# Transformer layer with two attention groups, rotary positions and gated feed-forward block

A Trainium2 kernel in raw Bass, and a series of changes to it. Each change is traced through the code, then its result is given.

The kernel streams all weights in units through a ring of four slots: the sync engine loads `stage`, the scalar engine makes `w_hi`, the vector engine makes `w_lo`, and the tensor engine multiplies and raises `s_used` once per unit. Four quads of 24 units project queries, keys and values for four heads each; 32 output-projection units, 16 feed-forward iterations and 16 down iterations follow. The attention of one quad's heads is interleaved with the units of the next quad, or with the output projection for the last one: scores go to `S_BANK`, while transposed probabilities, head outputs and sums of squares share `O_BANK`. Each unit's `high_part` and `low_part` wait until the unit four earlier has been used, and counted semaphores order every other handover between engines.

## The inputs

The reference program's inputs, by name, type and shape:

~~~text
x: float32 [1, 256, 2048]
positions: int32 [1, 256]
attn_pre_g: float32 [1, 2048]
w_qkv: float32 [1, 2048, 6144]
moba_out_g: float32 [1, 1024]
dil_out_g: float32 [1, 1024]
w_o: float32 [1, 2048, 2048]
attn_post_g: float32 [1, 2048]
ffn_pre_g: float32 [1, 2048]
w_gate: float32 [1, 2048, 8192]
w_up: float32 [1, 2048, 8192]
conv_w: float32 [1, 3, 8192]
conv_b: float32 [1, 8192]
w_down: float32 [1, 8192, 2048]
ffn_post_g: float32 [1, 2048]
~~~

## The kernel

This version passes the check below. Parts that the changes do not touch are left out, as marked.

~~~python
from contextlib import ExitStack
import concourse.bass as bass
from concourse import mybir
ALU = mybir.AluOpType
ACT = mybir.ActivationFunctionType
AX_X = mybir.AxisListType.X
F32 = mybir.dt.float32
F32R = mybir.dt.float32r
I32 = mybir.dt.int32
P = 128
SEQ = 256
D = 2048
DFF = 4 * D
DH = 128
HEADS = D // DH
GROUP_HEADS = HEADS // 2
GROUP_W = GROUP_HEADS * DH
TT = SEQ // P
KT = D // P
FT = DFF // P
CHUNK = 512
CT = CHUNK // P
QUADS = HEADS // CT
CHUNKS_PER_GROUP = GROUP_W // CHUNK
UNIT = 1024
RING = 4
CHUNK_UNITS = KT // 2
QUAD_UNITS = 3 * CHUNK_UNITS
OUT_CHUNKS = D // CHUNK
O_START = QUADS * QUAD_UNITS
O_UNITS = OUT_CHUNKS * CHUNK_UNITS
F_START = O_START + O_UNITS
F_ITERS = DFF // CHUNK
F_UNITS = 2 * CHUNK_UNITS
D_START = F_START + F_ITERS * F_UNITS
D_UNITS = 8
D_ITERS = FT // 4
KEYS = 3 * P
SCALE = float(DH) ** -0.5
EPS = 1e-6
ROT = DH // 4
NEG = -1e30
TWO_PI_PARTS = (6.28125, 2029 / 2.0 ** 20, 3.019915981956753e-07)
ROUND_MAGIC = 12582912.0
PI = 3.1415925
def wait_from(eng, sem, value):
    if not isinstance(value, int) or value > 0:
        eng.wait_ge(sem, value)
class Chain:
    def __init__(self, eng, sem):
        self.eng, self.sem, self.base, self.n = eng, sem, 0, 0
    def link(self, ins):
        ins.then_inc(self.sem, 1)
        self.n += 1
    def settle(self):
        self.eng.wait_ge(self.sem, self.base + self.n)
    def mark(self):
        return self.n
    def enter(self, i, first, per_step):
        self.entry = self.base + self.n
        self.base = (i - first) * per_step + self.entry
        self.per_step, self.n = per_step, 0
    def leave(self, steps):
        assert self.n == self.per_step, (self.n, self.per_step)
        self.base, self.n = self.entry + steps * self.per_step, 0
def layer_kernel(nc, x, positions, attn_pre_g, w_qkv, moba_dil_g, w_o, attn_post_g, ffn_pre_g,
                 w_gate, w_up, conv, w_down, ffn_post_g, identity, score_mask, key_count,
                 rope_cols, out):
    with ExitStack() as ctx:
        def sb(name, shape, dt=F32):
            return ctx.enter_context(nc.sbuf_tensor(name, shape, dt))
        def sem(name):
            return ctx.enter_context(nc.semaphore(name))
# ... lines 74 to 102 left out
        KIB = 1024
        ARENA = 81 * KIB
        arena = sb("arena", [P, ARENA // 4])
        arena_at = nc.sbuf_base - ARENA
        plan = {"at": 0}
        def place(name, shape, dt=F32, at=None):
            if at is not None:
                plan["at"] = at
            size = 4
            for n in shape[1:]:
                size *= n
            t = nc.alloc_sbuf_tensor_at(name, shape, dt, offset=arena_at + plan["at"])
            plan["at"] += size
            assert plan["at"] <= ARENA, (name, plan["at"])
            return t
# ... lines 118 to 122 left out
        V = place("V", [P, TT, CHUNK])
# ... lines 124 to 149 left out
        psum = ctx.enter_context(nc.psum_tensor("psum", [P, 8 * CHUNK], F32))
        bank = [psum[:, b * CHUNK:(b + 1) * CHUNK] for b in range(8)]
        Q_BANK, K_BANK, V_BANK, S_BANK, O_BANK = 0, 2, 4, 6, 7
        GATE_BANKS, UP_BANKS = (0, 1, 4, 5), (2, 3, 6, 7)
        SSQ_COL = KEYS
# ... lines 155 to 219 left out
        ATTEND_AT = (0, 4, 8, 12)
        ATTEND_TAIL = (0, 3, 6, 9)
        TAIL_UNITS = 12
        TAIL_END = TAIL_UNITS + RING - 1
        def q_done(i):
            return i * QUAD_UNITS + CHUNK_UNITS
        def k_done(i):
            return i * QUAD_UNITS + 2 * CHUNK_UNITS
        def v_done(i):
            return i * QUAD_UNITS + 3 * CHUNK_UNITS
        def y_done(c):
            return O_START + o_last[c] + 1
        def gate_done(i):
            return i * F_UNITS + (F_START + CHUNK_UNITS)
        def up_done(i):
            return i * F_UNITS + (F_START + F_UNITS)
        DOWN_DONE = D_START + D_ITERS * D_UNITS
# ... lines 237 to 246 left out
            def load(rnd, s, src, parts):
                wait_from(sp, s_lo, 4 * rnd + s - 3)
                dst = stage[s][:, :].rearrange("p (a n) -> p a n", a=parts)
                sp.dma_start(dst, src).then_inc(s_stage[s], 16)
# ... lines 251 to 254 left out
            def load_quad(i):
                for part in range(3):
                    col = (i // CHUNKS_PER_GROUP) * (3 * GROUP_W) + part * GROUP_W \
                        + (i % CHUNKS_PER_GROUP) * CHUNK
                    for kp in range(CHUNK_UNITS):
                        n = part * CHUNK_UNITS + kp
                        load(i * (QUAD_UNITS // RING) + n // RING, n % RING,
                             qkv_rows[:, 2 * kp:2 * kp + 2, bass.ds(col, CHUNK)], 2)
            def load_constants():
                sp.dma_start(cols[:, KT:2 * KT], ffn_pre_g).then_inc(s_const, 16)
                sp.dma_start(cols[:, 2 * KT:3 * KT], moba_dil_g).then_inc(s_const, 16)
                sp.dma_start(conv_c[:, :, :], conv).then_inc(s_const, 16)
                sp.dma_start(mask_t[:, :, :], score_mask.rearrange("g p k -> p g k")).then_inc(s_const, 16)
                sp.dma_start(count_t[:, :, :], key_count.rearrange("g p k -> p g k")).then_inc(s_const, 16)
                sp.dma_start(post_g[:, :], attn_post_g.to_broadcast((P, D))).then_inc(s_gain, 16)
                sp.dma_start(ffn_g[:, :], ffn_post_g.to_broadcast((P, D))).then_inc(s_gain, 16)
# ... lines 271 to 295 left out
        def _(act):
# ... lines 297 to 300 left out
            def high_part(rnd, s):
                act.wait_ge(s_stage[s], 16 * (rnd + 1))
                wait_from(act, s_used, 4 * rnd + s - 3)
                nc.scalar.copy(w_hi[s][:, :], stage[s][:, :]).then_inc(s_hi, 1)
            def residual_high(b, done, gain):
                act.wait_ge(s_xT, done + b + 1)
                for kk in range(2):
                    k = 2 * b + kk
                    nc.scalar.activation(hT_hi[:, k, :], bank[UP_BANKS[b % 4]][:, kk * SEQ:(kk + 1) * SEQ],
                                         ACT.Copy, scale=cols[:, gain + k:gain + k + 1]).then_inc(s_hT_hi, 1)
            def residual_sumsq(t):
                nc.scalar.activation(trash[:, t, :], resid[:, t, :], ACT.Square,
                                     accum_out=sumsq[:, t:t + 1]).then_inc(s_sumsq, 1)
            def attend(i, n, at, lag):
                for h in range(CT):
                    g = i * CT + (h - CT)
                    if n == at[h] + 4:
                        act.wait_ge(s_max, g + 1)
                        for t, (a, b) in enumerate(((0, P), (P, KEYS))):
                            nc.scalar.activation(exps[:, a:b], masked[:, a:b], ACT.Exp, scale=SCALE,
                                                 bias=neg_max[:, t:t + 1]).then_inc(s_exp, 1)
                    if n == at[h] + 6 + lag:
                        act.wait_ge(s_pT, g + 1)
                        nc.scalar.copy(pT[:, :], bank[O_BANK][:, 0:KEYS]).then_inc(s_pT_out, 1)
                    if n == at[h] + 7 + lag:
                        act.wait_ge(s_pv, g + 1)
                        nc.scalar.copy(oT[:, bass.ds(g, 1), :],
                                       bank[O_BANK][:, 0:SEQ]).then_inc(s_o_out, 1)
                        nc.scalar.activation(o_sq[:, :], bank[O_BANK][:, 0:SEQ],
                                             ACT.Square).then_inc(s_o_out, 1)
            def v_rows(i):
                act.wait_ge(s_used, v_done(i))
                for t in range(TT):
                    nc.scalar.activation(V[:, t, :], bank[V_BANK + t][:, :], ACT.Copy,
                                         scale=rms_row[:, t:t + 1]).then_inc(s_v_out, 1)
            def mix_high(half):
                act.wait_ge(s_mix, (half + 1) * CT)
                nc.scalar.copy(mixT_hi[:, half * CT:(half + 1) * CT, :],
                               oT[:, half * CT:(half + 1) * CT, :]).then_inc(s_mix_hi, 1)
            act.wait_ge(s_boot, 16 * 2)
            def quad(i):
                for n in range(QUAD_UNITS):
                    if isinstance(i, int) and i == 0:
                        if n < KT // 2:
                            residual_high(n, 0, 0)
                        if n in (8, 9):
                            for h in range(2):
                                act.wait_ge(s_x[h], 16 * TT)
                            residual_sumsq(n - 8)
                    high_part(i * (QUAD_UNITS // RING) + n // RING, n % RING)
                    if isinstance(i, int) and i == 0:
                        if n == 3:
                            act.wait_ge(s_angle, 1)
                            nc.scalar.activation(rope_sin[:, :], angle[:, :], ACT.Sin).then_inc(s_sin, 1)
                            nc.scalar.activation(rope_cos[:, :], cos_arg[:, :], ACT.Sin).then_inc(s_sin, 1)
                        continue
                    if n == 3:
                        v_rows(i - 1)
                    attend(i, n, ATTEND_AT, 1)
                    if isinstance(i, int) and n in (10, 14):
                        mix_high((n - 10) // 4)
            quad(0)
            act.wait_ge(s_const, 16 * 5)
            with act.Fori(1, QUADS - 1) as i:
                quad(i)
            quad(QUADS - 1)
            def y_squares(c, t, b, signal):
                wait_from(act, signal, c * TT + t)
                nc.scalar.activation(chunk_trash[:, :], bank[b][:, :], ACT.Square,
                                     accum_out=y_sumsq[:, t, c:c + 1]).then_inc(signal, 1)
            for m in range(O_UNITS):
                high_part((O_START + m) // RING, m % RING)
                if m == 3:
                    v_rows(QUADS - 1)
                attend(QUADS, m, ATTEND_TAIL, 0)
                if m == TAIL_END:
                    attend(QUADS, m + 1, ATTEND_TAIL, 0)
                    mix_high(2)
                    mix_high(3)
                for c in range(OUT_CHUNKS - 1):
                    if m == min(o_last[c] + 4, O_UNITS - 1):
                        act.wait_ge(s_used, y_done(c))
                        for t in range(TT):
                            y_squares(c, t, 2 * c + t, s_y_sq)
            def high_parts_ahead(n0, n1):
                for n in range(n0, n1):
                    high_part((F_START + n) // RING, n % RING)
# ... lines 388 to 392 left out
            def gate_cross_out(i, n):
                j = n - 11
                if not 0 <= j < CT:
                    return
                act.wait_ge(s_used, gate_done(i))
                if not (isinstance(i, int) and i == 0 and j < 2):
                    act.wait_ge(s_gate_out, i * CT + (j - 1))
                nc.scalar.copy(gate_cross[j % 2][:, :],
                               bank[GATE_BANKS[j]][:, SEQ:2 * SEQ]).then_inc(s_gate_cross, 1)
            def up_cross_out(i, n):
                j = n - 3
                if not 0 <= j < CT:
                    return
                act.wait_ge(s_used, up_done(i))
                if not (isinstance(i, int) and i == 0 and j < 2):
                    act.wait_ge(s_up_sum, i * CT + (j - 1))
                nc.scalar.copy(up_cross[j % 2][:, :],
                               bank[UP_BANKS[j]][:, SEQ:2 * SEQ]).then_inc(s_up_cross, 1)
            def ffn_gelu(i, n):
                j = n - 12
                if not 0 <= j < CT:
                    return
                wait_from(act, s_up_out, i * CT)
                act.wait_ge(s_conv, i * CT + j + 1)
                nc.scalar.activation(act_g[:, j, :], conv_acc[j % 2][:, :],
                                     ACT.Gelu_apprx_tanh).then_inc(s_gelu, 1)
# ... lines 419 to 430 left out
            def ffn(i):
                for n in range(F_UNITS):
                    high_part(i * (F_UNITS // RING) + F_START // RING + n // RING, n % RING)
                    up_cross_out(i - 1, n)
                    gate_cross_out(i, n)
                    ffn_gelu(i, n)
# ... lines 437 to 439 left out
            def down(i):
                for n in range(D_UNITS):
                    if n % 4 == 0:
# ... lines 443 to 447 left out
                        nc.scalar.copy(a_hi[kk][:, :, :],
                                       aT[:, bass.ds(i * 4 + 2 * kk, 2), :]).then_inc(s_a_hi, 1)
                    high_part(i * (D_UNITS // RING) + D_START // RING + n // RING, n % RING)
                    if isinstance(i, int) and i == 0 and n == RING - 1:
# ... lines 452 to 457 left out
            def down_squares(t, half):
                b = (t * OUT_CHUNKS + 2 * half) * CHUNK
                nc.scalar.activation(square_out[:, 2 * t + half, :], psum[:, b:b + UNIT], ACT.Square,
                                     accum_out=y_sumsq[:, t, half:half + 1]).then_inc(s_d_sq, 1)
# ... lines 462 to 476 left out
        def _(pool):
            chain = Chain(pool, s_pool)
            nc.gpsimd.memset(ones[:, :], 1.0).then_inc(s_ones, 1)
            nc.gpsimd.memset(minus_half[:, :], -0.5).then_inc(s_half, 1)
            pool.wait_ge(s_half, 1)
            def inverse_root(k, dst=rms_row):
                pool.wait_ge(s_var, k + 1)
                nc.gpsimd.tensor_tensor(dst[:, :], var[:, :], minus_half[:, :], ALU.pow).then_inc(s_rms, 1)
            inverse_root(0)
            pool.wait_ge(s_table, 1)
            def rotate(idx, t, h):
                sh = shuffled[h % 2]
                pool.wait_ge(s_shuf, idx + 1)
                chain.link(nc.gpsimd.tensor_tensor(t[0:ROT, h, :], t[0:ROT, h, :], rope_cos[:, :], ALU.mult))
                chain.link(nc.gpsimd.tensor_tensor(sh[:, :], sh[:, :], rope_sin[:, :], ALU.mult))
                chain.settle()
                nc.gpsimd.tensor_tensor(t[0:ROT, h, :], t[0:ROT, h, :], sh[:, :], ALU.add).then_inc(s_rope, 1)
            def rotate_quad(i):
                for part, t in enumerate((qT, kT)):
                    for h in range(CT):
                        rotate(i * (2 * CT) + part * CT + h, t, h)
# ... lines 498 to 507 left out
            def scale_gelu(i, j):
                pool.wait_ge(s_gelu, i * CT + j + 1)
                nc.gpsimd.tensor_tensor(act_g[:, j, :], act_g[:, j, :], rms_bc[:, :],
                                        ALU.mult).then_inc(s_gelu_rms, 1)
            pool.wait_ge(s_bc_copied, 4)
            with pool.Fori(0, F_ITERS) as i:
                for j in range(CT):
                    scale_gelu(i, j)
            for t in range(TT):
                pool.wait_ge(s_var, 6 + t)
                nc.gpsimd.tensor_tensor(rms_row[:, t:t + 1], var[:, t:t + 1], minus_half[:, t:t + 1],
                                        ALU.pow).then_inc(s_rms, 1)
        @block.vector
        def _(dve):
            chain = Chain(dve, s_dve)
            def low_part(rnd, s):
                dve.wait_ge(s_hi, 4 * rnd + s + 1)
                wait_from(dve, s_used, 4 * rnd + s - 3)
                nc.vector.tensor_tensor(w_lo[s][:, :], stage[s][:, :], w_hi[s][:, :].bitcast(F32),
                                        ALU.subtract).then_inc(s_lo, 1)
            def residual_low(b, done, gain):
                dve.wait_ge(s_hT_hi, done + 2 * b + 2)
                for kk in range(2):
                    k = 2 * b + kk
                    nc.vector.scalar_tensor_tensor(
                        out=hT_lo[:, k, :], in0=bank[UP_BANKS[b % 4]][:, kk * SEQ:(kk + 1) * SEQ],
                        scalar=cols[:, gain + k:gain + k + 1], in1=hT_hi[:, k, :].bitcast(F32),
                        op0=ALU.mult, op1=ALU.subtract).then_inc(s_hT_lo, 1)
            def mean_square(width):
                nc.vector.tensor_scalar(var[:, :], sumsq[:, :], 1.0 / width, EPS,
                                        ALU.mult, ALU.add).then_inc(s_var, 1)
            def diagonals(k, factor=rms_row):
                dve.wait_ge(s_rms, k + 1)
                for t in range(TT):
                    nc.vector.tensor_scalar(diag[:, t, :], ident[:, :], factor[:, t:t + 1], None,
                                            ALU.mult).then_inc(s_diag, 1)
            def keep_broadcast(k, dst, b):
                dve.wait_ge(s_bc, k + 1)
                nc.vector.tensor_copy(dst[:, :], bank[b][:, 0:SEQ]).then_inc(s_bc_copied, 1)
            dve.wait_ge(s_rope_in, 32)
            chain.link(nc.vector.tensor_copy(turns[:, :], pos_i[:, :]))
# ... lines 549 to 565 left out
            nc.vector.tensor_scalar(cos_arg[:, :], cos_arg[:, :], -1.0, 1.5707963267948966,
                                    ALU.mult, ALU.add).then_inc(s_angle, 1)
            dve.wait_ge(s_boot, 16 * 2)
            def sign_sines():
                dve.wait_ge(s_sin, 2)
                nc.vector.tensor_scalar(rope_sin[:, :], rope_sin[:, :], rope_c[:, 1:2], None,
                                        ALU.mult).then_inc(s_table, 1)
            def attend(i, n, at, group):
                for h in range(CT):
                    g = i * CT + (h - CT)
                    if n == at[h] + 4:
                        dve.wait_ge(s_score, g + 1)
                        chain.link(nc.vector.tensor_tensor(masked[:, :], bank[S_BANK][:, 0:KEYS],
                                                           mask_t[:, group, :], ALU.add))
                        chain.settle()
                        for t, (a, b) in enumerate(((0, P), (P, KEYS))):
                            chain.link(nc.vector.tensor_reduce(row_max[:, t:t + 1], masked[:, a:b], AX_X,
                                                               ALU.max))
                        chain.settle()
                        nc.vector.tensor_scalar(neg_max[:, :], row_max[:, :], -SCALE, None,
                                                ALU.mult).then_inc(s_max, 1)
                    if n == at[h] + 5:
                        dve.wait_ge(s_exp, 2 * g + 2)
                        for t, (a, b) in enumerate(((0, P), (P, KEYS))):
                            chain.link(nc.vector.tensor_tensor_reduce(
                                probs[:, a:b], exps[:, a:b],
                                count_t[:, group, a:b],
                                1.0, 0.0, ALU.mult, ALU.add, den[:, t:t + 1]))
                        chain.settle()
                        chain.link(nc.vector.reciprocal(rden[:, :], den[:, :]))
                        chain.settle()
                        for t, (a, b) in enumerate(((0, P), (P, KEYS))):
                            nc.vector.tensor_scalar(probs[:, a:b], probs[:, a:b], rden[:, t:t + 1], None,
                                                    ALU.mult).then_inc(s_prob, 1)
            def take_head(i, part, h):
                t, b, done, left = ((qT, Q_BANK, q_done, s_q_out), (kT, K_BANK, k_done, s_k_out))[part]
# ... lines 602 to 604 left out
                nc.vector.tensor_tensor(t[:, h, :], bank[b + h // 2][:, (h % 2) * SEQ:(h % 2 + 1) * SEQ],
                                        rms_bc[:, :], ALU.mult).then_inc(left, 1)
                dve.wait_ge(left, i * CT + h + 1)
                idx = i * (2 * CT) + part * CT + h
                wait_from(dve, s_rope, idx - 1 if not (isinstance(i, int) and i == 0 and part == 0 and h < 2)
                          else 0)
                nc.vector.tensor_copy(wait_carrier[:, :], t[0:ROT, h, 0:1])
                nc.vector.stream_shuffle(shuffled[h % 2][:, :], t[0:ROT, h, :],
                                         [(c + ROT // 2) % ROT for c in range(ROT)]).then_inc(s_shuf, 1)
            Q_AT, K_AT = (12, 13, 14, 18), (19, 20, 21, 22)
            def group_stats(g):
                dve.wait_ge(s_ssq, (g + 1) * GROUP_HEADS)
                a = SSQ_COL + g * 2 * GROUP_HEADS
                chain.link(nc.vector.tensor_reduce(
                    sumsq[:, :], bank[O_BANK][:, a:a + 2 * GROUP_HEADS].rearrange("p (h t) -> p t h", t=TT),
                    AX_X, ALU.add))
                chain.settle()
                mean_square(GROUP_W)
            def mix_heads(half):
                for k in range(half * CT, (half + 1) * CT):
                    nc.vector.scalar_tensor_tensor(out=oT[:, k, :], in0=oT[:, k, :],
                                                   scalar=cols[:, 2 * KT + k:2 * KT + k + 1],
                                                   in1=group_bc[:, :], op0=ALU.mult,
                                                   op1=ALU.mult).then_inc(s_mix, 1)
            def mix_low(half):
                dve.wait_ge(s_mix_hi, half + 1)
                sl = slice(half * CT, (half + 1) * CT)
                nc.vector.tensor_tensor(mixT_lo[:, sl, :], oT[:, sl, :], mixT_hi[:, sl, :].bitcast(F32),
                                        ALU.subtract).then_inc(s_mix_lo, 1)
            def quad(i):
                first = isinstance(i, int) and i == 0
                last = isinstance(i, int) and i == QUADS - 1
                for n in range(QUAD_UNITS):
                    if first and n < KT // 2:
                        residual_low(n, 0, 0)
                    low_part(i * (QUAD_UNITS // RING) + n // RING, n % RING)
                    if first and n == 5:
                        sign_sines()
                    if first and n == 10:
                        dve.wait_ge(s_sumsq, TT)
                        mean_square(D)
                    if first and n == 11:
                        diagonals(0)
                    if first and n == 12:
                        keep_broadcast(0, rms_bc, S_BANK)
                        dve.wait_ge(s_bc_copied, 1)
                    if last and n == 0:
                        group_stats(0)
                        diagonals(1, group_row)
                    if last and n == 3:
                        keep_broadcast(1, group_bc, O_BANK)
                        dve.wait_ge(s_bc_copied, 2)
                    if last and n in (7, 10):
                        mix_heads((n - 7) // 3)
                    if last and n in (10, 14):
                        mix_low((n - 10) // 4)
                    if not first:
                        attend(i, n, ATTEND_AT, 1 if last else 0)
                    for h in range(CT):
                        if n == Q_AT[h]:
                            take_head(i, 0, h)
                        if n == K_AT[h]:
                            take_head(i, 1, h)
# ... lines 668 to 674 left out
            def take_y(c, t, k):
                dve.wait_ge(s_y_sq, k + 1)
                nc.vector.tensor_tensor(y_gain[:, t, c * CHUNK:(c + 1) * CHUNK], bank[2 * c + t][:, :],
                                        post_g[:, c * CHUNK:(c + 1) * CHUNK], ALU.mult).then_inc(s_y_out, 1)
            dve.wait_ge(s_gain, 32)
            for m in range(O_UNITS):
                low_part((O_START + m) // RING, m % RING)
                attend(QUADS, m, ATTEND_TAIL, 1)
                if m == TAIL_END:
                    group_stats(1)
                    diagonals(2, group_row)
                    keep_broadcast(2, group_bc, S_BANK)
                    dve.wait_ge(s_bc_copied, 3)
                    mix_heads(2)
                    mix_heads(3)
# ... lines 690 to 705 left out
            def add_y(c):
                cs = slice(c * CHUNK, (c + 1) * CHUNK)
                for t in range(TT):
                    nc.vector.scalar_tensor_tensor(out=resid[:, t, cs], in0=y_gain[:, t, cs],
                                                   scalar=rms_row[:, t:t + 1], in1=resid[:, t, cs],
                                                   op0=ALU.mult, op1=ALU.add).then_inc(s_resid, 1)
            def take_gate(i, n):
                j = n - 11
# ... lines 714 to 717 left out
                def col(w):
                    return conv_c[:, w, bass.ds(f, 1)]
# ... lines 720 to 725 left out
                nc.vector.tensor_tensor(gate[:, :], bank[GATE_BANKS[j]][:, 0:SEQ], gate_cross[j % 2][:, :],
                                        ALU.add).then_inc(s_gate_out, 1)
                dve.wait_ge(s_gate_out, f + 1)
                chain.link(nc.vector.tensor_tensor(gate[:, :], gate[:, :], rms_bc[:, :], ALU.mult))
# ... lines 730 to 735 left out
                nc.vector.scalar_tensor_tensor(out=acc[:, 2:SEQ], in0=gate[:, 0:SEQ - 2], scalar=col(0),
                                               in1=acc[:, 2:SEQ], op0=ALU.mult, op1=ALU.add).then_inc(s_conv, 1)
            def take_up(i, n):
                j = n - 3
# ... lines 740 to 746 left out
                nc.vector.tensor_tensor(up_sum[:, :], bank[UP_BANKS[j]][:, 0:SEQ], up_cross[j % 2][:, :],
                                        ALU.add).then_inc(s_up_sum, 1)
                dve.wait_ge(s_up_sum, f + 1)
                dve.wait_ge(s_gelu_rms, f + 1)
                nc.vector.tensor_tensor(aT[:, bass.ds(f, 1), :], up_sum[:, :],
                                        act_g[:, j, :], ALU.mult).then_inc(s_up_out, 1)
            add_y(0)
            take_y(c, 1, c * TT + 1)
            for n in range(F_UNITS):
# ... lines 756 to 772 left out
                if n == 10:
                    keep_broadcast(3, rms_bc, S_BANK)
                    dve.wait_ge(s_bc_copied, 4)
                take_gate(0, n)
            def ffn(i):
                for n in range(F_UNITS):
                    low_part(i * (F_UNITS // RING) + F_START // RING + n // RING, n % RING)
                    take_up(i - 1, n)
                    take_gate(i, n)
# ... lines 782 to 786 left out
            def down(i):
                for n in range(D_UNITS):
                    if n % 4 == 0:
                        kk = n // 4
                        dve.wait_ge(s_a_hi, i * 2 + kk + 1)
                        nc.vector.tensor_tensor(a_lo[kk][:, :, :], aT[:, bass.ds(i * 4 + 2 * kk, 2), :],
                                                a_hi[kk][:, :, :].bitcast(F32), ALU.subtract).then_inc(s_a_lo, 1)
                    low_part(i * (D_UNITS // RING) + D_START // RING + n // RING, n % RING)
                    if isinstance(i, int) and i == 0 and n == RING - 1:
                        for j in range(CT):
                            take_up(F_ITERS - 1, 3 + j)
# ... lines 798 to 800 left out
            def take_down(t, half):
                b = (t * OUT_CHUNKS + 2 * half) * CHUNK
                hs = slice(half * UNIT, (half + 1) * UNIT)
                nc.vector.tensor_tensor(y_out[:, t, hs], psum[:, b:b + UNIT], ffn_g[:, hs],
                                        ALU.mult).then_inc(s_d_out, 1)
            def finish_rows(t):
                take_down(t, 1)
# ... lines 808 to 812 left out
                nc.vector.tensor_scalar(var[:, t:t + 1], sumsq[:, t:t + 1], 1.0 / D, EPS,
                                        ALU.mult, ALU.add).then_inc(s_var, 1)
                dve.wait_ge(s_rms, 6 + t)
                dve.wait_ge(s_d_out, 2 * t + 2)
                for c in range(OUT_CHUNKS):
                    cs = slice(c * CHUNK, (c + 1) * CHUNK)
                    nc.vector.scalar_tensor_tensor(out=y_out[:, t, cs], in0=y_out[:, t, cs],
                                                   scalar=rms_row[:, t:t + 1], in1=resid[:, t, cs],
                                                   op0=ALU.mult, op1=ALU.add).then_inc(s_res, 1)
            dve.wait_ge(s_first_rows, 1)
            finish_rows(0)
# ... lines 824 to 826 left out
        def _(pe):
            def transpose_residual(b, b_done):
                if b >= 4:
                    pe.wait_ge(s_hT_lo, b_done + 2 * (b - 4) + 2)
                for kk in range(2):
                    for t in range(TT):
                        k = 2 * b + kk
                        ins = nc.tensor.transpose(bank[UP_BANKS[b % 4]][:, kk * SEQ + t * P:kk * SEQ + (t + 1) * P],
                                                  resid[:, t, k * P:(k + 1) * P], ident[:, :])
                ins.then_inc(s_xT, 1)
            def broadcast(k, b):
                pe.wait_ge(s_diag, (k + 1) * TT)
                for t in range(TT):
                    ins = nc.tensor.matmul(bank[b][:, t * P:(t + 1) * P], ones[:, :], diag[:, t, :],
                                           start=True, stop=True)
                ins.then_inc(s_bc, 1)
            def column_unit(rnd, s, kp, first_bank):
                pe.wait_ge(s_lo, 4 * rnd + s + 1)
                for kk in range(2):
                    k = 2 * kp + kk
                    for j in range(CT):
# ... lines 848 to 853 left out
                        ins = nc.tensor.matmul(o, w_lo[s][:, w], hT_hi[:, k, :], start=False,
                                               stop=(k == KT - 1), skip_group_check=True)
                ins.then_inc(s_used, 1)
            def split_unit(rnd, s, kp, banks):
                pe.wait_ge(s_lo, 4 * rnd + s + 1)
                for kk in range(2):
                    k = 2 * kp + kk
                    for j in range(CT):
# ... lines 862 to 864 left out
                        ins = nc.tensor.matmul(bank[banks[j]][:, SEQ:2 * SEQ], w_lo[s][:, w],
                                               hT_hi[:, k, :], start=False, stop=(k == KT - 1),
                                               skip_group_check=True)
                ins.then_inc(s_used, 1)
            def row_unit(rnd, s, kp, banks, hi, lo, last):
                pe.wait_ge(s_lo, 4 * rnd + s + 1)
                for kk in range(2):
                    k = 2 * kp + kk
                    w = slice(kk * CHUNK, (kk + 1) * CHUNK)
                    for t in range(TT):
                        ts = slice(t * P, (t + 1) * P)
                        o = bank[banks + t][:, :]
                        nc.tensor.matmul(o, lo[:, k, ts], w_hi[s][:, w], start=(k == 0), stop=False,
                                         skip_group_check=True)
                        nc.tensor.matmul(o, hi[:, k, ts], w_lo[s][:, w], start=False, stop=False,
                                         skip_group_check=True)
                        ins = nc.tensor.matmul(o, hi[:, k, ts], w_hi[s][:, w], start=False, stop=last and kk == 1,
                                               skip_group_check=True)
                ins.then_inc(s_used, 1)
            def attend(i, n, at, lag):
                for h in range(CT):
                    g = i * CT + (h - CT)
                    hs = slice(h * DH, (h + 1) * DH)
                    if n == at[h] + 3 + lag:
                        pe.wait_ge(s_pT_out, g + 1)
                        pe.wait_ge(s_v_out, i * TT)
                        o = bank[O_BANK]
                        nc.tensor.matmul(o[:, 0:P], V[:, 0, hs], pT[:, 0:P], start=True, stop=True)
                        nc.tensor.matmul(o[:, P:SEQ], V[:, 0, hs], pT[:, P:SEQ], start=True, stop=False)
                        nc.tensor.matmul(o[:, P:SEQ], V[:, 1, hs], pT[:, SEQ:KEYS], start=False,
                                         stop=True).then_inc(s_pv, 1)
                    if n == at[h] + 4 + 2 * lag:
                        pe.wait_ge(s_o_out, 2 * g + 2)
                        for t in range(TT):
                            ins = nc.tensor.matmul(bank[O_BANK][:, bass.ds(g * 2 + (SSQ_COL + t), 1)],
                                                   o_sq[:, t * P:(t + 1) * P], ones[:, 0:1],
                                                   start=True, stop=True)
                        ins.then_inc(s_ssq, 1)
                for h in range(CT):
                    g = i * CT + (h - CT)
                    if n == at[h]:
                        pe.wait_ge(s_rope, i * (2 * CT) + (h - CT + 1))
                        o = bank[S_BANK]
                        nc.tensor.matmul(o[:, 0:P], qT[:, h, 0:P], kT[:, h, 0:P], start=True, stop=True)
                        nc.tensor.matmul(o[:, P:KEYS], qT[:, h, P:SEQ], kT[:, h, :], start=True,
                                         stop=True).then_inc(s_score, 1)
                    if n == at[h] + 2 + lag:
                        pe.wait_ge(s_prob, 2 * g + 2)
                        for j in range(3):
                            ins = nc.tensor.transpose(bank[O_BANK][:, j * P:(j + 1) * P],
                                                      probs[:, j * P:(j + 1) * P], ident[:, :])
                        ins.then_inc(s_pT, 1)
            pe.wait_ge(s_boot, 16 * 2)
            pe.wait_ge(s_ones, 1)
            def quad(i):
                first = isinstance(i, int) and i == 0
                last = isinstance(i, int) and i == QUADS - 1
                for n in range(QUAD_UNITS):
                    rnd, s, kp = i * (QUAD_UNITS // RING) + n // RING, n % RING, n % CHUNK_UNITS
                    if first and n < KT // 2:
                        pe.wait_ge(s_hT_lo, 2 * n + 2)
                    if not first and n == 0:
                        pe.wait_ge(s_q_out, i * CT)
                    if not first and n == CHUNK_UNITS:
                        pe.wait_ge(s_k_out, i * CT)
                    if n == 2 * CHUNK_UNITS:
                        if first:
                            pe.wait_ge(s_hT_lo, KT)
                        else:
                            pe.wait_ge(s_v_out, i * TT)
                    if n < 2 * CHUNK_UNITS:
                        column_unit(rnd, s, kp, (Q_BANK, K_BANK)[n // CHUNK_UNITS])
                    else:
                        row_unit(rnd, s, kp, V_BANK, hT_hi, hT_lo, kp == CHUNK_UNITS - 1)
                    if first and n < 6:
                        if n == 2:
                            pe.wait_ge(s_x[1], 16 * TT)
                        transpose_residual(n + 2, 0)
                    if first and n == 9:
                        broadcast(0, S_BANK)
                    if last and n == 0:
                        broadcast(1, O_BANK)
                    if last and n == 2:
                        pe.wait_ge(s_bc_copied, 2)
                    if not first:
                        attend(i, n, ATTEND_AT, 1)
            pe.wait_ge(s_x[0], 16 * TT)
            for b in range(2):
                transpose_residual(b, 0)
            quad(0)
            with pe.Fori(1, QUADS - 1) as i:
                quad(i)
            quad(QUADS - 1)
            pe.wait_ge(s_mix_lo, 2)
            pe.wait_ge(s_q_out, QUADS * CT)
            for m, (c, kp) in enumerate(o_units):
                if m == 4:
                    pe.wait_ge(s_k_out, QUADS * CT)
                if m == 8:
                    pe.wait_ge(s_v_out, QUADS * TT)
                if m == TAIL_UNITS:
                    attend(QUADS, m, ATTEND_TAIL, 0)
                    attend(QUADS, m + 1, ATTEND_TAIL, 0)
                    broadcast(2, S_BANK)
                    pe.wait_ge(s_bc_copied, 3)
                    pe.wait_ge(s_mix_lo, 4)
                row_unit((O_START + m) // RING, m % RING, kp, 2 * c, mixT_hi, mixT_lo, m == o_last[c])
                if m < TAIL_UNITS:
                    attend(QUADS, m, ATTEND_TAIL, 0)
            def transpose_updated(b):
                pe.wait_ge(s_resid, (b // 2 + 1) * TT)
                transpose_residual(b, KT)
            pe.wait_ge(s_y_out, (OUT_CHUNKS - 1) * TT)
            for b in range(2):
                transpose_updated(b)
            def ffn(i):
                first = isinstance(i, int) and i == 0
                for n in range(F_UNITS):
# ... lines 983 to 986 left out
                    if first and n == CHUNK_UNITS:
                        pe.wait_ge(s_hT_lo, 2 * KT)
                        broadcast(3, S_BANK)
                        pe.wait_ge(s_bc_copied, 4)
                    if not first and n == CHUNK_UNITS:
                        pe.wait_ge(s_up_sum, i * CT)
# ... lines 993 to 999 left out
            with pe.Fori(1, F_ITERS) as i:
                ffn(i)
            def down_rows_of(n, t, first):
                kk, half, s, k = n // 4, n % 2, n % RING, (n // 2) % 2
                ts = slice(t * P, (t + 1) * P)
                for a, w in ((a_lo, w_hi), (a_hi, w_lo), (a_hi, w_hi)):
                    for c in range(2):
                        ins = nc.tensor.matmul(
                            bank[t * OUT_CHUNKS + 2 * half + c], a[kk][:, k, ts],
                            w[s][:, c * CHUNK:(c + 1) * CHUNK],
                            start=(first and n < 2 and a is a_lo), stop=False, skip_group_check=True)
                return ins
            def down(i):
                first = isinstance(i, int) and i == 0
                for n in range(D_UNITS):
                    kk = n // 4
                    if n % 4 == 0:
                        pe.wait_ge(s_a_lo, i * 2 + kk + 1)
                    if first and n == 0:
                        pe.wait_ge(s_gate_out, FT)
# ... lines 1020 to 1022 left out
                    for t in range(TT):
                        ins = down_rows_of(n, t, first)
                    ins.then_inc(s_used, 1)
            down(0)
            with pe.Fori(1, D_ITERS - 1) as i:
                down(i)
            i = D_ITERS - 1
            for n in range(RING):
                pe.wait_ge(s_a_lo, i * 2 + 1)
                pe.wait_ge(s_lo, i * D_UNITS + (D_START + n + 1))
                for t in range(TT):
                    ins = down_rows_of(n, t, False)
                ins.then_inc(s_used, 1)
            for t in range(TT):
                for n in range(RING, D_UNITS):
# ... lines 1038 to 1041 left out
                    if t == 1:
                        ins.then_inc(s_used, 1)
                if t == 0:
                    ins.then_inc(s_first_rows, 1)
def _columns(v):
    import numpy as np
    return np.ascontiguousarray(np.asarray(v).reshape(-1, P).T)
def _shape_constants():
# ... lines 1050 to 1059 left out
    rope = np.stack([np.tile(freq, 2), np.repeat(np.float32([-1, 1]), half)], axis=1).astype(np.float32)
    return np.eye(P, dtype=np.float32), mask, count.astype(np.float32), rope
def kernel(x, positions, attn_pre_g, w_qkv, moba_out_g, dil_out_g, w_o, attn_post_g,
# ... lines 1063 to 1086 left out
    for name, a in arrays.items():
        a = np.ascontiguousarray(a)
        feeds[f"in_{name}"] = a
        args.append(nc.dram_tensor(f"in_{name}", a.shape, mybir.dt.from_np(a.dtype), kind="ExternalInput").ap())
    args.append(nc.dram_tensor("out", (SEQ, D), F32, kind="ExternalOutput").ap())
# ... lines 1092 to 1095 left out
~~~

## The check

Each version is built for the chip and then run in the instruction-level simulator with its race detector on. The run must end, and the outputs must be finite and agree with the reference within bounds. A version can fail by a data race (a PSUM bank conflict among them), a semaphore race, a deadlock, NaN or inf, wrong values, a read of memory that it has not written, or a refusal by the build. The simulator fills memory that was never written with NaN and refuses most reads of bytes that still belong to an earlier tile.

## Change 1, to the kernel above

~~~diff
--- before.py
+++ after.py
@@ -319,10 +319,10 @@
                         for t, (a, b) in enumerate(((0, P), (P, KEYS))):
                             nc.scalar.activation(exps[:, a:b], masked[:, a:b], ACT.Exp, scale=SCALE,
                                                  bias=neg_max[:, t:t + 1]).then_inc(s_exp, 1)
-                    if n == at[h] + 6 + lag:
+                    if n == at[h] + 6:
                         act.wait_ge(s_pT, g + 1)
                         nc.scalar.copy(pT[:, :], bank[O_BANK][:, 0:KEYS]).then_inc(s_pT_out, 1)
-                    if n == at[h] + 7 + lag:
+                    if n == at[h] + 7:
                         act.wait_ge(s_pv, g + 1)
                         nc.scalar.copy(oT[:, bass.ds(g, 1), :],
                                        bank[O_BANK][:, 0:SEQ]).then_inc(s_o_out, 1)
~~~

On the scalar engine, `attend` makes the copy into `pT` and the two reads of the head's output from `O_BANK` at `at[h] + 6` and `at[h] + 7`, without `lag`. Two things are to be checked: whether `s_pT` and `s_pv` can reach `g + 1` without any `high_part` issued after those waits, and whether `pT` and `o_sq` are rewritten only after the tensor engine's reads for the previous head.

In a quad, let a be `at[h]`. The tensor engine still has `lag` 1: transposes follow unit a + 3, value matmuls follow unit a + 4. The transposes wait for `s_prob` at 2g + 2, which the vector engine raises at a + 5. That needs the `high_part` of unit a + 5 and the exponentials of a + 4, both issued ahead of the scalar engine's wait on `s_pT` at a + 6. The value matmuls need unit a + 4 and the `s_pT_out` of a + 6, ahead of the wait on `s_pv` at a + 7. Neither wait depends on a later `high_part`. The tail already passed `lag` 0.

The next head's copy into `pT` waits for `s_pT` at g + 2, raised by transposes at a + 7, behind head g's value matmuls at a + 4. Its write of `o_sq` waits for `s_pv` at g + 2, raised at a + 8, behind the sum-of-squares matmuls at a + 6. The Trainium skill, "TensorE: Matmul & The Clock Gate", says matmuls complete in program order, so the old reads are over at both rewrites.

Verdict: it passes the check.

Result: the version passed the check.

## Change 2, on top of change 1

~~~diff
--- before.py
+++ after.py
@@ -311,7 +311,7 @@
             def residual_sumsq(t):
                 nc.scalar.activation(trash[:, t, :], resid[:, t, :], ACT.Square,
                                      accum_out=sumsq[:, t:t + 1]).then_inc(s_sumsq, 1)
-            def attend(i, n, at, lag):
+            def attend(i, n, at):
                 for h in range(CT):
                     g = i * CT + (h - CT)
                     if n == at[h] + 4:
@@ -356,7 +356,7 @@
                         continue
                     if n == 3:
                         v_rows(i - 1)
-                    attend(i, n, ATTEND_AT, 1)
+                    attend(i, n, ATTEND_AT)
                     if isinstance(i, int) and n in (10, 14):
                         mix_high((n - 10) // 4)
             quad(0)
@@ -372,9 +372,9 @@
                 high_part((O_START + m) // RING, m % RING)
                 if m == 3:
                     v_rows(QUADS - 1)
-                attend(QUADS, m, ATTEND_TAIL, 0)
+                attend(QUADS, m, ATTEND_TAIL)
                 if m == TAIL_END:
-                    attend(QUADS, m + 1, ATTEND_TAIL, 0)
+                    attend(QUADS, m + 1, ATTEND_TAIL)
                     mix_high(2)
                     mix_high(3)
                 for c in range(OUT_CHUNKS - 1):
@@ -586,6 +586,8 @@
                                                 ALU.mult).then_inc(s_max, 1)
                     if n == at[h] + 5:
                         dve.wait_ge(s_exp, 2 * g + 2)
+                        if isinstance(i, int) and i == QUADS:
+                            dve.wait_ge(s_pT, g)
                         for t, (a, b) in enumerate(((0, P), (P, KEYS))):
                             chain.link(nc.vector.tensor_tensor_reduce(
                                 probs[:, a:b], exps[:, a:b],
@@ -613,13 +615,9 @@
                                          [(c + ROT // 2) % ROT for c in range(ROT)]).then_inc(s_shuf, 1)
             Q_AT, K_AT = (12, 13, 14, 18), (19, 20, 21, 22)
             def group_stats(g):
-                dve.wait_ge(s_ssq, (g + 1) * GROUP_HEADS)
-                a = SSQ_COL + g * 2 * GROUP_HEADS
-                chain.link(nc.vector.tensor_reduce(
-                    sumsq[:, :], bank[O_BANK][:, a:a + 2 * GROUP_HEADS].rearrange("p (h t) -> p t h", t=TT),
-                    AX_X, ALU.add))
-                chain.settle()
-                mean_square(GROUP_W)
+                dve.wait_ge(s_ssq, g + 1)
+                nc.vector.tensor_scalar(var[:, :], bank[O_BANK][:, SSQ_COL:SSQ_COL + TT], 1.0 / GROUP_W, EPS,
+                                        ALU.mult, ALU.add).then_inc(s_var, 1)
             def mix_heads(half):
                 for k in range(half * CT, (half + 1) * CT):
                     nc.vector.scalar_tensor_tensor(out=oT[:, k, :], in0=oT[:, k, :],
@@ -637,6 +635,9 @@
                 for n in range(QUAD_UNITS):
                     if first and n < KT // 2:
                         residual_low(n, 0, 0)
+                    if last and n == 6:
+                        keep_broadcast(1, group_bc, O_BANK)
+                        dve.wait_ge(s_bc_copied, 2)
                     low_part(i * (QUAD_UNITS // RING) + n // RING, n % RING)
                     if first and n == 5:
                         sign_sines()
@@ -881,11 +882,11 @@
                         ins = nc.tensor.matmul(o, hi[:, k, ts], w_hi[s][:, w], start=False, stop=last and kk == 1,
                                                skip_group_check=True)
                 ins.then_inc(s_used, 1)
-            def attend(i, n, at, lag):
+            def attend(i, n, at):
                 for h in range(CT):
                     g = i * CT + (h - CT)
                     hs = slice(h * DH, (h + 1) * DH)
-                    if n == at[h] + 3 + lag:
+                    if n == at[h] + 3:
                         pe.wait_ge(s_pT_out, g + 1)
                         pe.wait_ge(s_v_out, i * TT)
                         o = bank[O_BANK]
@@ -893,7 +894,7 @@
                         nc.tensor.matmul(o[:, P:SEQ], V[:, 0, hs], pT[:, P:SEQ], start=True, stop=False)
                         nc.tensor.matmul(o[:, P:SEQ], V[:, 1, hs], pT[:, SEQ:KEYS], start=False,
                                          stop=True).then_inc(s_pv, 1)
-                    if n == at[h] + 4 + 2 * lag:
+                    if n == at[h] + 4:
                         pe.wait_ge(s_o_out, 2 * g + 2)
                         for t in range(TT):
                             ins = nc.tensor.matmul(bank[O_BANK][:, bass.ds(g * 2 + (SSQ_COL + t), 1)],
@@ -908,7 +909,7 @@
                         nc.tensor.matmul(o[:, 0:P], qT[:, h, 0:P], kT[:, h, 0:P], start=True, stop=True)
                         nc.tensor.matmul(o[:, P:KEYS], qT[:, h, P:SEQ], kT[:, h, :], start=True,
                                          stop=True).then_inc(s_score, 1)
-                    if n == at[h] + 2 + lag:
+                    if n == at[h] + 2:
                         pe.wait_ge(s_prob, 2 * g + 2)
                         for j in range(3):
                             ins = nc.tensor.transpose(bank[O_BANK][:, j * P:(j + 1) * P],
@@ -947,7 +948,7 @@
                     if last and n == 2:
                         pe.wait_ge(s_bc_copied, 2)
                     if not first:
-                        attend(i, n, ATTEND_AT, 1)
+                        attend(i, n, ATTEND_AT)
             pe.wait_ge(s_x[0], 16 * TT)
             for b in range(2):
                 transpose_residual(b, 0)
@@ -963,14 +964,14 @@
                 if m == 8:
                     pe.wait_ge(s_v_out, QUADS * TT)
                 if m == TAIL_UNITS:
-                    attend(QUADS, m, ATTEND_TAIL, 0)
-                    attend(QUADS, m + 1, ATTEND_TAIL, 0)
+                    attend(QUADS, m, ATTEND_TAIL)
+                    attend(QUADS, m + 1, ATTEND_TAIL)
                     broadcast(2, S_BANK)
                     pe.wait_ge(s_bc_copied, 3)
                     pe.wait_ge(s_mix_lo, 4)
                 row_unit((O_START + m) // RING, m % RING, kp, 2 * c, mixT_hi, mixT_lo, m == o_last[c])
                 if m < TAIL_UNITS:
-                    attend(QUADS, m, ATTEND_TAIL, 0)
+                    attend(QUADS, m, ATTEND_TAIL)
             def transpose_updated(b):
                 pe.wait_ge(s_resid, (b // 2 + 1) * TT)
                 transpose_residual(b, KT)
~~~

The change drops `lag` everywhere, makes `group_stats` read two `SSQ_COL` columns, adds an `s_pT` wait and adds a `keep_broadcast(1, ...)` at unit 6. Two things are to be checked: whether the two columns hold the whole group's sum when `s_ssq` reaches `g + 1`, and whether `O_BANK` still holds the broadcast at each `keep_broadcast(1, ...)` and `s_bc_copied` counts what its waiters expect.

The tensor engine still writes each head's sums to columns `g * 2 + (SSQ_COL + t)`, each with `start=True`, and raises `s_ssq` once per head. `group_stats` now reads columns 384 and 385 and waits for a count of 1 or 2. Those columns hold head 0 alone, out of eight heads in a group, so the statistic is wrong. That shows only when outputs are compared at the end.

In the last quad the vector engine copies the broadcast at unit 3, taking `s_bc_copied` from 1 to 2. That lets the tensor engine past `pe.wait_ge(s_bc_copied, 2)` at its unit 2, on to the transposes of head 8, which wait only for `s_prob` at 18. The vector engine raises 18 at unit 5. Its next instruction is the added copy at unit 6, whose `s_bc` wait for 2 is already met.

The transposes write `O_BANK`, bank 7, while that copy reads the same bank, and neither waits for the other. The extra increment also makes `s_bc_copied` 3 before the tail's waits for 3, but those lie later.

Verdict: it fails with a data race.

Result: the version failed with a data race.

~~~text
PsumBankConflict: PSUM bank conflict (core 0): PE WRITE(psum) and the earlier DVE READ(psum) both use PSUM bank 7, partitions 0-31, and nothing orders them: the earlier instruction is DVE instruction #285 and engine PE is only synchronized with DVE instructions through #284. Two engines may not access one 2048-byte PSUM bank within the same 32-partition quadrant at the same time, reads included and whether or not their bytes overlap (here partitions 0-127 on DVE and 0-127 on PE): the bank is one single-ported RAM per partition and the hardware does not arbitrate. On trn2 the NEFF runs to completion and NRT reports TRAINIUM_NC_ERROR_TYPE_PSUM_COLLISION (NRT_EXEC_COMPLETED_WITH_ERR, code 1004), a colliding read can return corrupted data and a colliding Activation or DVE write is mostly dropped; measured for every pairing of a PE write, an Activation read or write and a DVE read or write in one block, clean across quadrants and across banks. Order the two with a semaphore wait, or put them on different banks. (neuron-cc's scheduler fences such pairs, in a pass concourse does not run; Tile serializes the accesses to each PSUM bank.)
[cut]
~~~

## Change 3, on top of change 1

~~~diff
--- before.py
+++ after.py
@@ -311,7 +311,7 @@
             def residual_sumsq(t):
                 nc.scalar.activation(trash[:, t, :], resid[:, t, :], ACT.Square,
                                      accum_out=sumsq[:, t:t + 1]).then_inc(s_sumsq, 1)
-            def attend(i, n, at, lag):
+            def attend(i, n, at):
                 for h in range(CT):
                     g = i * CT + (h - CT)
                     if n == at[h] + 4:
@@ -356,7 +356,7 @@
                         continue
                     if n == 3:
                         v_rows(i - 1)
-                    attend(i, n, ATTEND_AT, 1)
+                    attend(i, n, ATTEND_AT)
                     if isinstance(i, int) and n in (10, 14):
                         mix_high((n - 10) // 4)
             quad(0)
@@ -372,9 +372,9 @@
                 high_part((O_START + m) // RING, m % RING)
                 if m == 3:
                     v_rows(QUADS - 1)
-                attend(QUADS, m, ATTEND_TAIL, 0)
+                attend(QUADS, m, ATTEND_TAIL)
                 if m == TAIL_END:
-                    attend(QUADS, m + 1, ATTEND_TAIL, 0)
+                    attend(QUADS, m + 1, ATTEND_TAIL)
                     mix_high(2)
                     mix_high(3)
                 for c in range(OUT_CHUNKS - 1):
@@ -881,11 +881,11 @@
                         ins = nc.tensor.matmul(o, hi[:, k, ts], w_hi[s][:, w], start=False, stop=last and kk == 1,
                                                skip_group_check=True)
                 ins.then_inc(s_used, 1)
-            def attend(i, n, at, lag):
+            def attend(i, n, at):
                 for h in range(CT):
                     g = i * CT + (h - CT)
                     hs = slice(h * DH, (h + 1) * DH)
-                    if n == at[h] + 3 + lag:
+                    if n == at[h] + 3:
                         pe.wait_ge(s_pT_out, g + 1)
                         pe.wait_ge(s_v_out, i * TT)
                         o = bank[O_BANK]
@@ -893,7 +893,7 @@
                         nc.tensor.matmul(o[:, P:SEQ], V[:, 0, hs], pT[:, P:SEQ], start=True, stop=False)
                         nc.tensor.matmul(o[:, P:SEQ], V[:, 1, hs], pT[:, SEQ:KEYS], start=False,
                                          stop=True).then_inc(s_pv, 1)
-                    if n == at[h] + 4 + 2 * lag:
+                    if n == at[h] + 4:
                         pe.wait_ge(s_o_out, 2 * g + 2)
                         for t in range(TT):
                             ins = nc.tensor.matmul(bank[O_BANK][:, bass.ds(g * 2 + (SSQ_COL + t), 1)],
@@ -908,7 +908,7 @@
                         nc.tensor.matmul(o[:, 0:P], qT[:, h, 0:P], kT[:, h, 0:P], start=True, stop=True)
                         nc.tensor.matmul(o[:, P:KEYS], qT[:, h, P:SEQ], kT[:, h, :], start=True,
                                          stop=True).then_inc(s_score, 1)
-                    if n == at[h] + 2 + lag:
+                    if n == at[h] + 2:
                         pe.wait_ge(s_prob, 2 * g + 2)
                         for j in range(3):
                             ins = nc.tensor.transpose(bank[O_BANK][:, j * P:(j + 1) * P],
@@ -947,7 +947,7 @@
                     if last and n == 2:
                         pe.wait_ge(s_bc_copied, 2)
                     if not first:
-                        attend(i, n, ATTEND_AT, 1)
+                        attend(i, n, ATTEND_AT)
             pe.wait_ge(s_x[0], 16 * TT)
             for b in range(2):
                 transpose_residual(b, 0)
@@ -963,14 +963,14 @@
                 if m == 8:
                     pe.wait_ge(s_v_out, QUADS * TT)
                 if m == TAIL_UNITS:
-                    attend(QUADS, m, ATTEND_TAIL, 0)
-                    attend(QUADS, m + 1, ATTEND_TAIL, 0)
+                    attend(QUADS, m, ATTEND_TAIL)
+                    attend(QUADS, m + 1, ATTEND_TAIL)
                     broadcast(2, S_BANK)
                     pe.wait_ge(s_bc_copied, 3)
                     pe.wait_ge(s_mix_lo, 4)
                 row_unit((O_START + m) // RING, m % RING, kp, 2 * c, mixT_hi, mixT_lo, m == o_last[c])
                 if m < TAIL_UNITS:
-                    attend(QUADS, m, ATTEND_TAIL, 0)
+                    attend(QUADS, m, ATTEND_TAIL)
             def transpose_updated(b):
                 pe.wait_ge(s_resid, (b // 2 + 1) * TT)
                 transpose_residual(b, KT)
~~~

The tensor engine's `attend` loses `lag`, so in the quads its transposes, value matmuls and sum-of-squares matmuls come one, one and two units earlier. Two things are to be checked: whether `s_prob`, `s_pT_out` and `s_o_out` can be raised without any unit issued after the waits on them, and whether `keep_broadcast(1, ...)` has read `O_BANK` before the last quad's first transposes overwrite it.

With a for `at[h]`, the tensor engine now waits for `s_prob` after unit a + 2, `s_pT_out` after a + 3 and `s_o_out` after a + 4. `high_part` and `low_part` of unit N wait for `s_used` at N - 3, meaning units through N - 4. The vector engine raises `s_prob` at a + 5, needing units through a + 1. The scalar engine raises `s_pT_out` at a + 6 and `s_o_out` at a + 7, needing units through a + 2 and a + 3, plus the transposes and value matmuls issued one unit ahead of each wait. Every needed unit precedes its wait. The tail already passed `lag` 0.

In the last quad `broadcast(1, O_BANK)` is issued at unit 0 and copied by the vector engine at unit 3, whose `low_part` needs units only through the previous quad. That copy makes `s_bc_copied` 2. The tensor engine's `pe.wait_ge(s_bc_copied, 2)` at n = 2 stands above `attend(i, n, ATTEND_AT)`, so the transposes at `at[0] + 2` = 2 follow it. For later heads the `s_o_out` wait at a + 4 precedes the next transposes at a + 6.

Verdict: it passes the check.

Result: the version passed the check.

## Change 4, on top of change 3

~~~diff
--- before.py
+++ after.py
@@ -893,13 +893,8 @@
                         nc.tensor.matmul(o[:, P:SEQ], V[:, 0, hs], pT[:, P:SEQ], start=True, stop=False)
                         nc.tensor.matmul(o[:, P:SEQ], V[:, 1, hs], pT[:, SEQ:KEYS], start=False,
                                          stop=True).then_inc(s_pv, 1)
-                    if n == at[h] + 4:
+                    if n == at[h] + 5:
                         pe.wait_ge(s_o_out, 2 * g + 2)
-                        for t in range(TT):
-                            ins = nc.tensor.matmul(bank[O_BANK][:, bass.ds(g * 2 + (SSQ_COL + t), 1)],
-                                                   o_sq[:, t * P:(t + 1) * P], ones[:, 0:1],
-                                                   start=True, stop=True)
-                        ins.then_inc(s_ssq, 1)
                 for h in range(CT):
                     g = i * CT + (h - CT)
                     if n == at[h]:
@@ -908,7 +903,7 @@
                         nc.tensor.matmul(o[:, 0:P], qT[:, h, 0:P], kT[:, h, 0:P], start=True, stop=True)
                         nc.tensor.matmul(o[:, P:KEYS], qT[:, h, P:SEQ], kT[:, h, :], start=True,
                                          stop=True).then_inc(s_score, 1)
-                    if n == at[h] + 2:
+                    if n == at[h] + 3:
                         pe.wait_ge(s_prob, 2 * g + 2)
                         for j in range(3):
                             ins = nc.tensor.transpose(bank[O_BANK][:, j * P:(j + 1) * P],
~~~

The tensor engine's `attend` loses the `o_sq` matmuls with their `s_ssq` increment, and its `s_o_out` wait and `probs` transposes each move one unit later. Two things are to be checked: whether the `s_ssq` count that `group_stats` waits for is still reached, and whether each head's transposes raise `s_pT` ahead of the same head's `s_pT_out` wait in the tensor engine's program order.

In the version it starts from, each head raised `s_ssq` once, and `group_stats(0)` waits for `(g + 1) * GROUP_HEADS` = 8. The diff deletes that increment together with the matmuls that fill the `SSQ_COL` columns, so the vector engine's wait loses its source. The wait stands in the last quad at n = 0, which is unit 72 of the stream.

The first head attended is g = 0, in quad 1 with `at[0]` = 0. At n = 3, after unit 27, the tensor engine enters `attend`. Its first loop meets `n == at[h] + 3` and executes `pe.wait_ge(s_pT_out, g + 1)`, a wait for 1. The transposes now carry the same condition but stand in the second loop, behind that wait, so `s_pT` is still 0.

The scalar engine reaches n = 6, since `high_part` of unit 30 needs `s_used` at 27, covering units 0 to 26. There `act.wait_ge(s_pT, g + 1)` waits for 1 before the copy that would raise `s_pT_out`. Each engine waits for the other's increment, with both counts at 0, and the ring stops behind them, well before unit 72.

Verdict: it deadlocks.

Result: the version deadlocked.

~~~text
DeadlockException: Deadlock detected!
simulate(): machine quiescent with 8 timeline(s) still parked — deadlock:
  Core 0: ACT waits for PE, PE waits for ACT.
  The program has branches, so an instruction said to be still to come may never run.
  Core 0: ACT is stuck at I-860 (TensorCopy, kernel.py:324): probs_transposed (Sem137) is 0 and must be >= 1. PE I-4479 (Matmult, kernel.py:909) would add 1, but comes 7 instructions after I-4465, where PE is stuck; 11 more instructions would add to it.
  Core 0: PE is stuck at I-4465 (RegisterAlu, just before kernel.py:892): pT_evacuated (Sem138) is 0 and must be >= 1. ACT I-860 (TensorCopy, kernel.py:324) would add 1, but ACT is stuck at it; 11 more instructions would add to it.
[cut]
~~~
